# A change to a kernel

A Trainium2 kernel in raw Bass. Each change is traced through the code before it is run; then its result is given, and at the end why.

## The inputs

From the reference program:

~~~python
D_MODEL = 1024
BATCH = 1
SEQ = 256
DEPTH = 2
N_EVEN = (DEPTH + 1) // 2
N_ODD = DEPTH // 2
HEAD_DIM = 64
CONV_W = 3
A_W = D_MODEL // 2
B_W = D_MODEL - A_W
POOL_WINDOWS = (2, 4, 8, 16)
N_POOL = len(POOL_WINDOWS)
POOL_G = B_W // N_POOL
EV_IN_W = 3 * A_W + B_W
MIX_W = A_W + B_W
H_FOX = D_MODEL // (2 * HEAD_DIM)
H_MOBA = D_MODEL // (2 * HEAD_DIM)
H_ATT = H_FOX + H_MOBA
ATT_W = H_ATT * HEAD_DIM
OD_IN_W = 3 * ATT_W + H_FOX
ATTN_SCALE = HEAD_DIM ** -0.5
FOX_Q_BLOCK = 128
MOBA_BLOCK = 256
MOBA_TOPK = 3
MOBA_Q_CHUNK = 32
T5_BUCKETS = 32
T5_MAX_DIST = 128
FORGET_BIAS_INIT = 2.0
D_FF = 2816
RMS_EPS = 1e-6
DEPTH_2 = 1
N_SB_HEADS = 8
N_DIFF_HEADS = 4
N_DIFF_MAPS = 2 * N_DIFF_HEADS
SB_WIDTH = N_SB_HEADS * HEAD_DIM
DIFF_V_DIM = 2 * HEAD_DIM
DIFF_WIDTH = N_DIFF_HEADS * DIFF_V_DIM
DIFF_QK_WIDTH = N_DIFF_MAPS * HEAD_DIM
MIX_WIDTH = SB_WIDTH + DIFF_WIDTH
IN_PROJ_WIDTH = 3 * SB_WIDTH + 2 * DIFF_QK_WIDTH + DIFF_WIDTH
CONV_WIDTH = 3
PLE_DIM = 256
def setup_inputs(seed=0):
    out = dict(first_inputs(seed))
    for name, value in second_inputs(seed + 1).items():
        if name != "x":
            out[name + "_2"] = value
    return out
def setup_inputs(seed=0):
    import zlib
    import numpy as np
    out = dict(_drawn_inputs(seed))
    spreads = {}
    factors = {'ffn_conv_b': 5.917,
     'lambda_q1_2': 6.802,
     'lambda_k1_2': 5.757,
     'lambda_q2_2': 171.904,
     'g_subln_2': 2.678,
     'conv_b_2': 4.535,
     'g_ple_2': 24.791,
     'lambda_k2_2': 64.0}
    for name, (base, spread) in spreads.items():
        noise = np.random.default_rng([zlib.crc32(name.encode()), seed]).standard_normal(out[name].shape)
        drawn = base * np.exp(spread * noise) if base else spread * noise
        out[name] = jnp.asarray(drawn.astype(out[name].dtype))
    for name, factor in factors.items():
        out[name] = (out[name] * factor).astype(out[name].dtype)
    return out
~~~

## The kernel

This version passes the check below. Parts that the changes do not touch are left out, as marked.

~~~python
import math
from contextlib import ExitStack
import concourse.bass as bass
import numpy as np
from concourse import mybir
P = 128
SEQ = 256
D = 1024
DC = D // P
FF = 2816
FC = FF // P
HALF = FC // 2
HD = 64
HEADS = 8
PAIRS = 8
PLE = 256 // P
RING = 4
SLOT = HALF * P
SPAN = 3 * P
TAPS = 3
EPS = 1e-6
NEG = -1e30
BUCKETS = 32
TABLE = 512
# ... lines 25 to 30 stand in the diff
LAMBDA_INIT = 0.8 - 0.6 * math.exp(0.0)
PHASES = [("even_in", 4, DC), ("even_out", 2, DC), ("up0", 11, DC), ("down0", 4, HALF),
          ("qkv0", 6, DC), ("out0", 2, DC), ("up1", 11, DC), ("down1", 4, HALF),
          ("qkv1", 6, DC), ("out1", 2, DC), ("up2", 11, DC), ("down2", 4, HALF),
          ("ple", 2, DC + PLE)]
POOL_SLOTS = {name: ((), ()) for name, _, _ in PHASES}
POOL_SLOTS |= {"even_in": ((2,), ()), "out0": ((0, 2), ()), "out1": ((0, 2), ())}
POOL_SLOTS |= {name: ((), (0, 2)) for name in ("up0", "up1", "up2")}
WIDE = ("up0", "up1")
VECTORS = [("mix0", DC), ("ffn0", DC), ("mix1", DC), ("ffn1", DC), ("attn2", DC), ("ffn2", DC),
           ("ple", DC), ("final", DC), ("even_taps", TAPS * 4), ("pool_scale", POOLS),
# ... lines 42 to 48 left out
def build_program(nc, streams, x_in, p_in, vectors_in, pool_in, gate_in, rel_in, onehot_in, count_in, out):
# ... lines 50 to 90 left out
    with ExitStack() as ctx:
        def sb(name, shape, dt=f32):
            return ctx.enter_context(nc.sbuf_tensor(name, shape, dt))
        def sem(name):
            return ctx.enter_context(nc.semaphore(name))
        h = sb("h", [P, DC, SEQ])
        xs = sb("xs", [P, DC, 2, SEQ], f32r)
        ys = sb("ys", [P, FC, 2, SEQ], f32r)
        ps = sb("ps", [P, PLE, 2, SEQ], f32r)
        raw = sb("raw", [P, RING, SLOT])
        wh = sb("wh", [P, RING, SLOT], f32r)
        wl = sb("wl", [P, RING, SLOT], f32r)
        qkv = sb("qkv", [P, 3 * DC, SEQ])
        bias = sb("bias", [P, HEADS + 1, SEQ])
        work = sb("work", [P, 5, 2 * SPAN])
        rstd = sb("rstd", [P, SEQ])
        acc = sb("acc", [P, SEQ])
        mid_acc = sb("mid_acc", [P, SEQ])
        mid_rstd = sb("mid_rstd", [P, SEQ])
        vec = sb("vec", [P, VECTOR_COLUMNS])
        gate_w = sb("gate_w", [P, DC, HEADS])
        gate_s = sb("gate_s", [P, 2, DC, HEADS], f32r)
        ident = sb("ident", [P, P])
        ones = sb("ones", [P, P])
        neg_tri = sb("neg_tri", [P, P])
        neg_ones = sb("neg_ones", [P, P])
        ident_r = sb("ident_r", [P, P], f32r)
        not_past_r = sb("not_past_r", [P, P], f32r)
        sel = sb("sel", [P, HEADS, P], f32r)
        fcum = sb("fcum", [P, SEQ])
        neg_fcum = sb("neg_fcum", [P, 2, SEQ], f32r)
        row_max = sb("row_max", [P, 2, 4])
        row_sum = sb("row_sum", [P, 2, 4])
        row_inv = sb("row_inv", [P, 2, 4])
        row_forget = sb("row_forget", [P, 2, HEADS])
        diff = sb("diff", [P, 4, SEQ])
        lam = sb("lam", [P, 10])
        token_rstd = sb("token_rstd", [P, 2])
# ... lines 129 to 134 stand in the diff
        pool_w = early[:, 1024:1024 + POOLS * P].rearrange("p (g d) -> p g d", g=POOLS)
        p_raw = early[:, 1536:1536 + PLE * SEQ].rearrange("p (c t) -> p c t", c=PLE)
        onehot = early[0:BUCKETS + 1, 2048:2048 + TABLE]
        rel = early[0:BUCKETS + 1, 2560:2560 + ROWS]
        table = early[0:ROWS, 3072:3072 + TABLE]
        not_past = early[:, 3584:3584 + P]
        sel_raw = early[:, 4096:4096 + HEADS * P].rearrange("p (a b) -> p a b", a=HEADS)
        def slot(n, a, b):
            return work[:, n, a:b]
        def two(n, width):
            return work[:, n, 0:2 * width].rearrange("p (c t) -> p c t", c=2)
# ... lines 146 to 166 left out
        psum = ctx.enter_context(nc.psum_tensor("psum", [P, 8, 512], f32))
        proj, aux = psum[:, 0:RING, :], psum[:, RING:2 * RING, :]
        QKV_BANKS = 3
        score_banks, turned_banks = psum[:, 3:5, :], psum[:, 5:7, :]
        spare_bank = psum[:, 6:7, 0:SEQ]
        out_bank, diff_stat = psum[:, 7, 0:SEQ], psum[:, 7, SEQ:2 * SEQ]
        gate_bank, forget_bank = psum[0:HEADS, 7, SEQ:2 * SEQ], psum[:, 6, SPAN + 2:SPAN + 2 + 2 * HEADS]
        token_bank = psum[:, 6, SPAN:SPAN + 2]
# ... lines 175 to 180 left out
        def qkv_bank(u):
            return psum[:, bank_use(u) % QKV_BANKS, 0:2 * SEQ if is_value(u) else SEQ]
        def scores_behind(kind, n):
            return n % 2 == 1 or kind == "stick"
        up_a, up_v = aux[:, 0:2, 0:SEQ], aux[:, 2:4, 0:SEQ]
        even_z, even_y, pool_y = aux[:, 0, 0:SEQ], aux[:, 1, 0:SEQ], aux[:, 2, 0:SEQ]
        def squares(n, parity):
            if n == 7:
                return last_square[:, parity:parity + 1, :]
            bank = (2 if n % 2 == 0 else RING) + parity
            return psum[:, bank:bank + 1, 0:SEQ]
        mid_square = aux[:, 0:2, 0:SEQ]
        stat, mid_stat = psum[:, 7, 0:SEQ], psum[:, 7, SEQ:2 * SEQ]
        last_stat, last_rows = psum[:, 4, SEQ:SEQ + 2], psum[:, 5, SEQ:2 * SEQ]
        raw_landed = [sem(f"raw_landed{s}") for s in range(RING)]
        x_landed = [sem(f"x_landed{n}") for n in range(4)]
        vectors_landed = sem("vectors_landed")
        pool_landed = sem("pool_landed")
        consts_landed = sem("consts_landed")
        hi_ready = sem("hi_ready")
        lo_ready = [sem(f"lo_ready{s}") for s in range(RING)]
        units_done = sem("units_done")
        bank_read = sem("bank_read")
        xh_ready = sem("xh_ready")
        xl_ready = sem("xl_ready")
        square_ready = sem("square_ready")
        square_used = sem("square_used")
        stat_ready = sem("stat_ready")
# ... lines 209 to 262 left out
        log1p_done = sem("log1p_done")
        soft_done = sem("soft_done")
        stick_done = sem("stick_done")
        diff_copied = sem("diff_copied")
        diff_sum = sem("diff_sum")
        diff_mean = sem("diff_mean")
        diff_guess = sem("diff_guess")
        diff_y = sem("diff_y")
        ple_in = sem("ple_in")
        ple_gate = sem("ple_gate")
        h_final = sem("h_final")
        gained = sem("gained")
# ... lines 275 to 280 stand in the diff
        def split_weights(q, s, width):
            if isinstance(q, int) and (q, s) in early_units:
                at = PAIRS * 2 * SEQ + s * 2 * DC * P
                return flat_ys[:, at:at + DC * P], flat_ys[:, at + DC * P:at + 2 * DC * P]
            return wh[:, s, 0:width], wl[:, s, 0:width]
        def unit_bank(name, i, s):
            if name == "out1" and isinstance(i, int) and i == 0 and s == RING - 1:
                return spare_bank
            return proj[:, s:s + 1, 0:SEQ]
        def column(name, m):
            if isinstance(m, int):
                return vec[:, COLUMN[name] + m:COLUMN[name] + m + 1]
            return vec[:, ds(m + COLUMN[name], 1)]
        def each_quad(engine, first, end, body, steps=None, per_quad=0):
            if end - first < 2:
                for i in range(first, end):
# ... lines 297 to 299 left out
            with engine.Fori(first, end) as i:
                if steps:
                    steps.base, steps.n = (i - first) * per_quad + begun, 0
# ... lines 303 to 305 left out
            if steps:
                steps.base, steps.n = 0, begun + per_quad * (end - first)
# ... lines 308 to 320 left out
        def _(sp):
            def load_unit(name, i, s):
                tiles = tiles_of[name]
                sp.dma_start(raw[:, s, 0:tiles * P], streams[name][ds(i * RING + s, 1), :, :].rearrange("u p n -> p (u n)"))\
                  .then_inc(raw_landed[s], 16)
            for n in range(4):
                if n == 3:
                    load_unit("even_in", 0, 1)
                sp.dma_start(h[:, 2 * n:2 * n + 2, :], x_in[:, 2 * n:2 * n + 2, :]).then_inc(x_landed[n], 16)
                if n == 0:
                    sp.dma_start(vec[:, :], vectors_in).then_inc(vectors_landed, 16)
# ... lines 332 to 334 left out
            for tile, source in ((counts, count_in), (pool_w, pool_in)):
                sp.dma_start(tile, source).then_inc(pool_landed, 16)
            for name, quads, _ in PHASES:
                def load_quad(i):
                    q = i + base[name]
                    for s in range(RING):
                        sp.wait_ge(lo_ready[s], q)
                        load_unit(name, i, s)
                if name == "even_in":
                    load_quad(1)
                    for tile, source in ((p_raw, p_in), (onehot, onehot_in), (rel, rel_in), (gate_w[:, :, :], gate_in)):
                        sp.dma_start(tile, source).then_inc(consts_landed, 16)
                each_quad(sp, 2 if name == "even_in" else 0, quads, load_quad)
# ... lines 348 to 354 stand in the diff
        def _(pool):
            steps = Steps(pool, pool_step)
            def split_phase(name, first, end):
                tiles = tiles_of[name]
                def split_quad(i):
                    q = i + base[name]
                    for s in pool_slots(name, q):
                        pool.wait_ge(hi_ready, q * RING + s + 1)
                        high, low = split_weights(q, s, tiles * P)
                        nc.gpsimd.tensor_tensor(low, raw[:, s, 0:tiles * P], high.bitcast(f32), ALU.subtract)\
                          .then_inc(lo_ready[s], 1)
                if name in ("out0", "out1"):
                    for i in range(first, end):
                        split_quad(i)
                else:
                    each_quad(pool, first, end, split_quad)
# ... lines 371 to 373 left out
            def window_sum(j):
# ... lines 375 to 382 left out
                nc.gpsimd.tensor_tensor(source[:, PAD:2 * PAD], source[:, PAD:2 * PAD], counts[:, j, :], ALU.mult).then_inc(window_sums, 1)
# ... lines 384 to 387 left out
            nc.gpsimd.memset(ident[:, :], 0.0)
            steps(nc.gpsimd.memset(sel_raw, 0.0))
            split_phase("even_in", 1, 2)
            pick(ident[:, :], ALU.not_equal, 1.0, 0, [[-1, P]], 1)
# ... lines 392 to 396 left out
            pick(sel_raw, ALU.not_equal, HD ** 0.5, -HD, [[-1, HEADS], [0, P]], 1).then_inc(masks_ready, 1)
            window_sum(2)
            window_sum(3)
            for name, quads, _ in PHASES[1:]:
                if name == "out1":
                    pool.wait_ge(mid_ready, 1)
                    for m in range(DC):
                        steps(nc.gpsimd.tensor_scalar(h[:, m, :], h[:, m, :], column("mid", m), None, ALU.mult))
                        nc.gpsimd.tensor_tensor(h[:, m, :], h[:, m, :], mid_rstd[:, :], ALU.mult).then_inc(h_scaled, 1)
                first, others = POOL_SLOTS[name]
                if first:
# ... lines 408 to 413 stand in the diff
            def round_unit(q, s, tiles):
                act.wait_ge(raw_landed[s], (q + 1) * 16)
                if not isinstance(q, int) or q >= 1 and (q, s) not in early_units:
                    act.wait_ge(units_done, q * RING + s - 3)
                nc.scalar.activation(split_weights(q, s, tiles * P)[0], raw[:, s, 0:tiles * P], ACT.Copy).then_inc(hi_ready, 1)
            def round_ahead(name, i, s):
                target, q = ahead(name, i, s)
                if target:
                    round_unit(q, s, tiles_of[target])
            def phase(name, body):
                last = quads_of[name] - 1
# ... lines 425 to 430 left out
            def norm_chunk(n, m, parity):
                wait_square(n, m)
                nc.scalar.activation(xs[:, ds(m, 1), 0, :], h[:, ds(m, 1), :], ACT.Identity,
                                     scale=column(VECTORS[n][0], m)).then_inc(xh_ready, 1)
                if n == MID:
                    nc.scalar.activation(mid_square[:, parity:parity + 1, :], h[:, ds(m, 1), :], ACT.Square, scale=column("mid", m))
                square_chunk(n, m, parity)
            def norm_root(n):
                nc.scalar.preload_act_table(ACT.Sqrt)
                act.wait_ge(stat_ready, n + 1)
                if n == MID:
                    act.wait_ge(mid_mean, 1)
                    nc.scalar.activation(root, mid_sum, ACT.Sqrt).then_inc(root_ready, 1)
                    nc.scalar.activation(mid_rms, stat, ACT.Sqrt, bias=eps[:, :], scale=1.0 / D).then_inc(mid_root, 1)
                else:
                    nc.scalar.activation(root, stat, ACT.Sqrt, bias=eps[:, :], scale=1.0 / D).then_inc(root_ready, 1)
            nc.scalar.preload_act_table(ACT.Identity)
            act.wait_ge(vectors_landed, 16)
            for n in range(4):
# ... lines 450 to 452 left out
                for m in (2 * n, 2 * n + 1):
                    nc.scalar.activation(xs[:, m, 0, :], h[:, m, :], ACT.Identity, scale=column("mix0", m)).then_inc(xh_ready, 1)
# ... lines 455 to 459 left out
            def copy_pooled(j):
                act.wait_ge(units_done, RING * j + 1)
                nc.scalar.activation(pool_raw, proj[:, 0, 0:SEQ], ACT.Copy).then_inc(pooled_in, 1)
# ... lines 463 to 465 left out
            def side_input():
                act.wait_ge(consts_landed, 4 * 16)
                nc.scalar.activation(gate_s[:, 0, :, :], gate_w[:, :, :], ACT.Copy)
                nc.scalar.activation(ps[:, :, 0, :], p_raw, ACT.Copy).then_inc(ph_ready, 1)
                act.wait_ge(lam_kept, 1)
                nc.scalar.activation(lam[:, 2:4], lam[:, 8:10], ACT.Exp).then_inc(lam_exp, 1)
            def round_ys(chunk, source, scale=1.0, func=ACT.Copy):
                nc.scalar.activation(ys[:, chunk, 0, :], source, func, scale=scale).then_inc(yh_ready, 1)
            for j in range(quads_of["even_in"]):
# ... lines 475 to 482 left out
                round_ys(2 * j + 1, pool_y, scale=column("pool_scale", j), func=ACT.Identity)
# ... lines 484 to 487 left out
            def residual_out(name, n):
                def body(i):
                    for s in range(RING):
                        final = final_unit(name, i, s)
                        if not final and not is_early(name, i, s):
# ... lines 493 to 495 left out
                        if final:
                            round_ahead(name, i, s)
                phase(name, body)
            def residual_down(name, n):
                def body(i):
                    for s in range(RING):
                        final = final_unit(name, i, s)
                        if not final:
# ... lines 504 to 507 left out
                        if final:
                            round_ahead(name, i, s)
                phase(name, body)
            def up(name, layer, func, chunks, both):
                taps, bias_name = f"taps{layer}", f"bias{layer}"
                def copy_high(name, i, s):
                    if name in WIDE:
                        act.wait_ge(units_done, (i + base[name]) * RING + s + 1)
                        nc.scalar.activation(high_sums[:, s % 2, :], proj[:, s, 0:SEQ], ACT.Copy).then_inc(high_copied, 1)
                def last_tap(target, padded, chunk):
                    nc.scalar.activation(target, padded[:, 2:2 + SEQ], ACT.Identity, bias=column(bias_name, chunk),
                                         scale=column(taps, chunk + 2 * chunks)).then_inc(conv_begun, 1)
                def round_product(p, c):
                    act.wait_ge(inner_ready, p + (layer * FC + 1))
                    nc.scalar.activation(ys[:, ds(p, 1), 0, :], up_a[:, c:c + 1, :], ACT.Copy).then_inc(yh_ready, 1)
# ... lines 523 to 547 left out
            def attention(layer, name, out_name):
                order = pairs[layer]
                def log1p(n):
                    N = PAIRS * layer + n
                    act.wait_ge(relu_done, stick_before(N) + 1)
                    steps(nc.scalar.activation(stick_l, score_banks[:, :, 0:SPAN], ACT.Abs, scale=HD ** -0.5))
                    steps(nc.scalar.activation(stick_l, stick_l, ACT.Exp, scale=-1.0))
                    nc.scalar.activation(stick_l, stick_l, ACT.Ln, bias=1.0).then_inc(log1p_done, 1)
                def softmax_exp(n):
# ... lines 557 to 559 left out
                    for half in range(2):
                        for b, (a, z) in enumerate(((0, P), (P, SPAN))):
                            at = 2 * b + half
                            last = nc.scalar.activation(e[:, half, a:z], e[:, half, a:z], ACT.Exp, scale=-1.0,
# ... lines 564 to 566 left out
                def copy_turned(n):
# ... lines 568 to 571 left out
                    if order[n][0] == "stick":
                        nc.scalar.activation(probs_t[n % 2], score_banks[:, :, 0:SPAN], ACT.Exp, scale=HD ** -0.5)\
                          .then_inc(stick_done, 1)
                    else:
                        m = 1 if order[n][0] == "diff" else 2
                        nc.scalar.activation(probs_t[n % 2][:, 0:m, :], turned_banks[:, 0:m, 0:SPAN], ACT.Copy)\
                          .then_inc(turned_read, 1)
                def read_values(g):
# ... lines 580 to 582 left out
                    for b in range(2):
                        last = nc.scalar.activation(qkv[:, u - 1:u + 3:3, b * P:(b + 1) * P],
                                                    qkv_bank(u)[:, b * SEQ:(b + 1) * SEQ].rearrange("p (c d) -> p c d", c=2),
                                                    ACT.Identity, scale=token_rstd[:, b:b + 1])
                    last.then_inc(values_read, 1)
                def round_out(n):
# ... lines 589 to 595 left out
                    nc.scalar.activation(diff_o[n % 2], out_bank, ACT.Copy)
                    nc.scalar.activation(diff_sq, out_bank, ACT.Square).then_inc(diff_copied, 1)
                def diff_root(n):
                    act.wait_ge(diff_mean, n + 1)
                    steps(nc.scalar.activation(diff_r, diff_x, ACT.Ln))
                    nc.scalar.activation(diff_r, diff_r, ACT.Exp, scale=-0.5).then_inc(diff_guess, 1)
# ... lines 602 to 605 left out
                def gate_logs():
                    act.wait_ge(fgate_in, 1)
                    steps(nc.scalar.activation(gate_l, gate_z, ACT.Abs))
                    steps(nc.scalar.activation(gate_l, gate_l, ACT.Exp, scale=-1.0))
# ... lines 610 to 646 left out
            for first, rows in ((0, 2 * HEADS), (2 * HEADS, 2)):
                act.dma_start(toeplitz_dram[first:first + rows],
                              bass.AP(table_dram.tensor, first * TABLE + P - 1, [[TABLE, rows], [-1, P], [1, SEQ]]))\
                   .then_inc(toeplitz_out, 16)
            act.wait_ge(masks_ready, 1)
            nc.scalar.activation(ident_r[:, :], ident[:, :], ACT.Copy)
            nc.scalar.activation(not_past_r[:, :], not_past, ACT.Copy)
            nc.scalar.activation(sel[:, :, :], sel_raw, ACT.Copy).then_inc(masks_rounded, 1)
# ... lines 655 to 663 left out
            residual_out("out0", 3)
            norm_root(3)
            load_bias(1)
            up("up1", 1, ACT.Silu, FC, False)
            residual_down("down1", 4)
            norm_root(4)
            nc.scalar.preload_act_table_set("natural_log_exp_and_others")
            attention(1, "qkv1", "out1")
            residual_out("out1", 5)
            norm_root(5)
            up("up2", 2, ACT.Gelu_apprx_tanh, 2 * FC, True)
# ... lines 675 to 680 stand in the diff
                    round_ahead("ple", i, s)
# ... lines 682 to 696 stand in the diff
            def split_unit(q, s, tiles):
                dve.wait_ge(hi_ready, q * RING + s + 1)
                high, low = split_weights(q, s, tiles * P)
                nc.vector.tensor_tensor(low, raw[:, s, 0:tiles * P], high.bitcast(f32), ALU.subtract).then_inc(lo_ready[s], 1)
            def split_ahead(name, i, s):
                target, q = ahead(name, i, s)
                if target and s not in pool_slots(target, q):
                    split_unit(q, s, tiles_of[target])
            def phase(name, body, per_quad=0):
                last = quads_of[name] - 1
                each_quad(dve, 0, last, lambda i: body(i), steps, per_quad)
                body(last)
            def norm_low(n, m):
                dve.wait_ge(xh_ready, m + (DC * n + 1))
                nc.vector.scalar_tensor_tensor(xs[:, ds(m, 1), 1, :], h[:, ds(m, 1), :], column(VECTORS[n][0], m),
                                               xs[:, ds(m, 1), 0, :].bitcast(f32), ALU.mult, ALU.subtract).then_inc(xl_ready, 1)
# ... lines 713 to 718 left out
            def norm_scale(n):
                if n == MID:
                    dve.wait_ge(stat_ready, n + 1)
                    steps(nc.vector.tensor_scalar(mid_sum, stat, EPS / D, EPS * EPS, ALU.mult, ALU.add))
                    nc.vector.scalar_tensor_tensor(mid_sum, mid_stat, 1.0 / D, mid_sum, ALU.mult, ALU.add).then_inc(mid_mean, 1)
                dve.wait_ge(root_ready, n + 1)
                nc.vector.reciprocal(rstd[:, :], root).then_inc(rstd_ready, 1)
                dve.wait_ge(rstd_ready, n + 1)
            def scaled(out_ap, s, q):
                dve.wait_ge(units_done, q * RING + s + 1)
                return nc.vector.tensor_tensor(out_ap, proj[:, s, 0:SEQ], rstd[:, :], ALU.mult)
            def low_ys(chunk, source, name, count):
                dve.wait_ge(yh_ready, count + (ys_base[name] + 1))
                nc.vector.tensor_tensor(ys[:, chunk, 1, :], source, ys[:, chunk, 0, :].bitcast(f32), ALU.subtract)\
# ... lines 733 to 738 left out
            def tap(out_ap, padded, taps, chunk, chunks, k):
                return nc.vector.scalar_tensor_tensor(out_ap, padded[:, k:k + SEQ], column(taps, chunk + k * chunks), out_ap,
                                                      ALU.mult, ALU.add)
# ... lines 742 to 745 left out
            for part in range(2):
                nc.vector.tensor_copy(neg_fcum[:, part, :], mid_acc[:, :])
            dve.wait_ge(vectors_landed, 16)
            L = COLUMN["lambdas"]
            nc.vector.tensor_tensor(lam[:, 0:2], vec[:, L:L + 2], vec[:, L + 2:L + 4], ALU.mult).then_inc(lam_prod, 1)
# ... lines 751 to 770 left out
            def small_work():
                A, M = COLUMN["attn2"], COLUMN["mid"]
                nc.vector.tensor_tensor(vec[:, A:A + DC], vec[:, A:A + DC], vec[:, M:M + DC], ALU.mult)
                dve.wait_ge(ph_ready, 1)
                nc.vector.tensor_tensor(gate_s[:, 1, :, :], gate_w[:, :, :], gate_s[:, 0, :, :].bitcast(f32), ALU.subtract)
                nc.vector.tensor_tensor(ps[:, :, 1, :], p_raw, ps[:, :, 0, :].bitcast(f32), ALU.subtract).then_inc(ps_ready, 1)
                dve.wait_ge(table_sum, 1)
                nc.vector.tensor_scalar(table, aux[0:ROWS, 3, :], HD ** 0.5, None, ALU.mult).then_inc(table_ready, 1)
                dve.wait_ge(lam_exp, 1)
                steps(nc.vector.tensor_tensor(lam[:, 4:5], lam[:, 3:4], lam[:, 2:3], ALU.subtract))
                nc.vector.tensor_scalar(lam[:, 5:6], lam[:, 4:5], -LAMBDA_INIT, None, ALU.add)
                nc.vector.tensor_scalar(lam[:, 6:7], column("subln", 0), SUBLN_KEEP, None, ALU.mult)
            steps(nc.vector.tensor_tensor(rstd_squared, rstd[:, :], rstd[:, :], ALU.mult))
            for j in range(quads_of["even_in"]):
                dve.wait_ge(units_done, RING * j + 2)
                dve.wait_ge(pooled_in, j + 1)
                nc.vector.tensor_tensor(even_c, proj[:, 1, 0:SEQ], rstd_squared, ALU.mult).then_inc(bank_read, 2)
# ... lines 788 to 791 left out
                nc.vector.tensor_tensor(pool_u[:, PAD:PAD + SEQ], even_z, rstd[:, :], ALU.mult).then_inc(z_scaled, 1)
                dve.wait_ge(units_done, RING * j + 3)
                dve.wait_ge(bank_read, RING * j + 2)
                nc.vector.tensor_tensor(even_cv[:, 2:2 + SEQ], proj[:, 2, 0:SEQ], even_c, ALU.mult).then_inc(bank_read, 1)
                dve.wait_ge(bank_read, RING * j + 3)
                steps(nc.vector.tensor_scalar(even_y, even_cv[:, 2:2 + SEQ], column("even_taps", j + 2 * 4), None, ALU.mult))
# ... lines 798 to 802 left out
                nc.vector.tensor_tensor(even_y, even_y, even_b, ALU.mult).then_inc(even_ready, 1)
                dve.wait_ge(window_sums, j + 1)
                sums = pool_b if j % 2 else pool_a
                nc.vector.scalar_tensor_tensor(pool_y, sums[:, PAD:PAD + SEQ], 1.0 / (2 << j), pool_u[:, PAD:PAD + SEQ],
                                               ALU.mult, ALU.subtract).then_inc(windowed, 1)
# ... lines 808 to 811 left out
                nc.vector.scalar_tensor_tensor(ys[:, 2 * j + 1, 1, :], pool_y, column("pool_scale", j),
                                               ys[:, 2 * j + 1, 0, :].bitcast(f32), ALU.mult, ALU.subtract).then_inc(ys_ready, 1)
# ... lines 814 to 819 left out
            def residual_out(name, n):
                clear_acc()
                def body(i):
                    q = i + base[name]
                    for s in range(RING):
# ... lines 825 to 828 left out
                        final = final_unit(name, i, s)
                        if not final and not is_early(name, i, s):
# ... lines 831 to 834 left out
                        if final:
                            split_ahead(name, i, s)
                phase(name, body)
            def residual_down(name, n):
                clear_acc()
                def body(i):
# ... lines 841 to 843 left out
                    for c in range(2):
# ... lines 845 to 851 left out
                        final = final_unit(name, i, 2 + c)
                        if not final:
# ... lines 854 to 857 left out
                        if final:
                            split_ahead(name, i, 3)
                phase(name, body, 2)
            def up(name, layer, chunks, both):
# ... lines 862 to 864 left out
                def product(p, c, value_unit):
# ... lines 866 to 870 left out
                    nc.vector.tensor_tensor(up_a[:, c, :], up_s[:, c, :], up_v[:, c, :], ALU.mult).then_inc(inner_ready, 1)
                def low_product(p, c):
                    dve.wait_ge(yh_ready, p + (ys_base[name] + 1))
                    nc.vector.tensor_tensor(ys[:, ds(p, 1), 1, :], up_a[:, c:c + 1, :], ys[:, ds(p, 1), 0, :].bitcast(f32),
                                            ALU.subtract).then_inc(ys_ready, 1)
# ... lines 876 to 903 left out
            def attention(layer, name, out_name):
                order = pairs[layer]
                def read_out(u):
                    dve.wait_ge(units_done, base[name] * RING + u + 1)
                    final = u == 3 * PAIRS - 1
                    if final:
                        dve.wait_ge(values_read, PAIRS // 2 * (layer + 1))
                    at = u - 1 if u % 6 > 3 else u
                    nc.vector.tensor_tensor(qkv[:, at, :], qkv_bank(u), rstd[:, :], ALU.mult).then_inc(bank_read, 1 + PAIRS if final else 1)
# ... lines 913 to 917 left out
                def logits(n):
# ... lines 919 to 927 left out
                    for half in range(2):
                        b = bias[:, HEADS if kind == "fox" else 2 * (c - 4) + half, :]
                        for block, (a, z, first) in enumerate(((0, P, P), (P, SPAN, 0))):
                            at = 2 * block + half
                            last = nc.vector.tensor_tensor_reduce(e[:, half, a:z], S[:, half, a:z], b[:, first:SEQ], -HD ** -0.5,
                                                                  -NEG, ALU.add, ALU.min, row_max[:, n % 2, at:at + 1])
                    if kind == "fox":
# ... lines 935 to 937 left out
                        steps(nc.vector.tensor_tensor(top, top, forget, ALU.subtract))
                        last = nc.vector.tensor_tensor(top, top, forget, ALU.add)
                    last.then_inc(logits_done, 1)
                def normalise(n):
# ... lines 942 to 944 left out
                    steps(nc.vector.reciprocal(inv, row_sum[:, n % 2, :]))
                    spans = ((0, P), (P, SPAN))
                    if order[n][0] != "diff":
                        for half in range(2):
                            for b, (a, z) in enumerate(spans):
                                at = 2 * b + half
                                last = nc.vector.tensor_scalar(e[:, half, a:z], e[:, half, a:z], inv[:, at:at + 1], None, ALU.mult)
                        last.then_inc(norm_done, 1)
                        return
                    for b in range(2):
                        at = 2 * b + 1
                        last = nc.vector.tensor_scalar(inv[:, at:at + 1], inv[:, at:at + 1], lam[:, 5:6], None, ALU.mult)
                    steps(last)
                    for b, (a, z) in enumerate(spans):
                        last = nc.vector.tensor_scalar(e[:, 1, a:z], e[:, 1, a:z], inv[:, 2 * b + 1:2 * b + 2], None, ALU.mult)
                    steps(last)
                    for b, (a, z) in enumerate(spans):
                        last = nc.vector.scalar_tensor_tensor(e[:, 0, a:z], e[:, 0, a:z], inv[:, 2 * b:2 * b + 1], e[:, 1, a:z],
                                                              ALU.mult, ALU.add)
# ... lines 964 to 970 left out
                def softplus(n):
# ... lines 972 to 974 left out
                    nc.vector.scalar_tensor_tensor(e, stick_l, HD ** 0.5, e, ALU.mult, ALU.add).then_inc(soft_done, 1)
                def diff_mean_square(n):
                    dve.wait_ge(diff_sum, n + 1)
                    nc.vector.tensor_scalar(diff_x, diff_stat, 1.0 / P, EPS, ALU.mult, ALU.add).then_inc(diff_mean, 1)
                def diff_scale(n):
                    dve.wait_ge(diff_guess, n + 1)
                    steps(nc.vector.tensor_tensor(diff_t, diff_r, diff_r, ALU.mult))
                    steps(nc.vector.scalar_tensor_tensor(diff_t, diff_t, -0.5, diff_x, ALU.mult, ALU.mult))
                    steps(nc.vector.scalar_tensor_tensor(diff_t, diff_t, 1.5, diff_r, ALU.add, ALU.mult))
                    nc.vector.scalar_tensor_tensor(diff_o[n % 2], diff_o[n % 2], lam[:, 6:7], diff_t, ALU.mult, ALU.mult).then_inc(diff_y, 1)
                def is_diff(n):
                    return 0 <= n < PAIRS and order[n][0] == "diff"
                def forget_sums():
                    dve.wait_ge(fgate_log, 1)
                    dve.wait_ge(fgate_in, 1)
                    steps(nc.vector.scalar_tensor_tensor(gate_z, gate_z, 0.0, gate_l, ALU.min, ALU.subtract))
                    steps(nc.vector.tensor_tensor_scan(fcum[0:HEADS, :], mid_acc[0:HEADS, :], gate_z, 0.0, ALU.add, ALU.add))
                    high = neg_fcum[0:HEADS, 0, :]
                    nc.vector.tensor_scalar(neg_fcum[HD:HD + HEADS, 0, :], fcum[0:HEADS, :], -1.0, None, ALU.mult)
                    steps(nc.vector.tensor_scalar(high, fcum[0:HEADS, :], -1.0, None, ALU.mult))
                    for a in (0, HD):
                        last = nc.vector.scalar_tensor_tensor(neg_fcum[a:a + HEADS, 1, :], fcum[0:HEADS, :], -1.0, high.bitcast(f32),
                                                              ALU.mult, ALU.subtract)
                    last.then_inc(f_sums, 1)
                if layer == 0:
                    dve.wait_ge(fgate_sum, 1)
                    steps(nc.vector.tensor_tensor(gate_z, gate_bank, rstd[0:HEADS, :], ALU.mult))
                    nc.vector.tensor_scalar(gate_z, gate_z, vec[0:HEADS, COLUMN["gate_bias"]:COLUMN["gate_bias"] + 1], None, ALU.add)\
                      .then_inc(fgate_in, 1)
                for j in range(PAIRS + 2):
# ... lines 1005 to 1013 left out
                    if j == 1:
                        read_token_rstd()
                        if layer == 1:
                            dve.wait_ge(mid_root, 1)
                            nc.vector.reciprocal(mid_rstd[:, :], mid_rms).then_inc(mid_ready, 1)
# ... lines 1019 to 1078 left out
            for i in range(quads_of["ple"]):
                q = i + base["ple"]
                for s in range(RING):
                    m = i * RING + s
                    scaled(ple_z[:, m % 2, 0:SEQ], s, q).then_inc(ple_in, 1)
                    split_ahead("ple", i, s)
                    if m:
                        add_square(7, m - 1, (m - 1) % 2)
                    dve.wait_ge(ple_gate, m + 1)
                    nc.vector.tensor_tensor(ple_t[:, m % 2, 0:SEQ], aux[:, s, 0:SEQ], ple_s[:, m % 2, 0:SEQ], ALU.mult)\
                      .then_inc(bank_read, 1)
                    dve.wait_ge(bank_read, q * RING + s + 1)
                    nc.vector.tensor_tensor(h[:, m, :], h[:, m, :], ple_t[:, m % 2, 0:SEQ], ALU.add).then_inc(h_final, 1)
            dve.wait_ge(h_final, DC)
# ... lines 1093 to 1101 stand in the diff
        def _(pe):
            def wide_unit(q, s, inputs, tiles, start=True, stop=True, ready=None, read=None, bank=None):
                bank = proj[:, s if bank is None else bank, :]
                if tiles[0] == 0:
                    pe.wait_ge(lo_ready[s], q + 1)
                    if start and read is not None:
                        pe.wait_ge(bank_read, read)
                for n, t in enumerate(tiles):
                    if ready:
                        ready(t)
                    first, last = start and n == 0, stop and n == len(tiles) - 1
                    w = slice(t * P, (t + 1) * P)
                    nc.tensor.matmul(bank, wh[:, s, w], inputs(t), start=first, stop=False)
# ... lines 1115 to 1120 left out
            def unit(q, s, bank, inputs, tiles, start=True, stop=True, ready=None, read=None):
# ... lines 1122 to 1126 left out
                for n, t in enumerate(tiles):
# ... lines 1128 to 1130 left out
                    first, last = start and n == 0, stop and n == len(tiles) - 1
                    w = slice(t * P, (t + 1) * P)
                    nc.tensor.matmul(bank, high_w[:, w], high, start=first, stop=False)
# ... lines 1134 to 1183 left out
            def down_phase(name, ys_name):
                def quad(i):
                    q = i + base[name]
                    for s in range(RING):
                        b, c = divmod(s, 2)
                        first = isinstance(i, int) and i == 0 and c == 0
                        ready = (lambda t: pe.wait_ge(ys_ready, ys_base[ys_name] + b * HALF + t + 1)) if first else None
# ... lines 1191 to 1199 left out
            def attention(layer, name, out_name, n_norm):
# ... lines 1201 to 1216 left out
                def value_unit(u):
                    s, bank, first = u % RING, qkv_bank(u), u % 6 == 2
                    pe.wait_ge(lo_ready[s], q0 + u // RING + 1)
                    for i in range(DC // 2):
                        t, w = i + (0 if first else DC // 2), slice(i * SEQ, (i + 1) * SEQ)
                        for b in range(2):
                            tokens, sums = slice(b * P, (b + 1) * P), bank[:, b * SEQ:(b + 1) * SEQ]
                            nc.tensor.matmul(sums, xs[:, t, 0, tokens], wh[:, s, w], start=first and i == 0 and b == 0, stop=False,
                                             skip_group_check=True)
                            nc.tensor.matmul(sums, xs[:, t, 0, tokens], wl[:, s, w], start=False, stop=False, skip_group_check=True)
                            last = nc.tensor.matmul(sums, xs[:, t, 1, tokens], wh[:, s, w], start=False,
                                                    stop=not first and i == DC // 2 - 1, skip_group_check=True)
                    last.then_inc(units_done, 1)
                def turn_rstd():
                    pe.wait_ge(rstd_ready, n_norm + 1)
                    for b in range(2):
                        last = nc.tensor.matmul(token_bank[:, b:b + 1], rstd[:, b * P:(b + 1) * P], ident[:, 0:1], start=b == 0, stop=True,
                                                skip_group_check=True)
# ... lines 1235 to 1237 left out
                def scores(n):
# ... lines 1239 to 1250 left out
                    if kind == "stick":
                        for _, rows, bank in heads:
                            nc.tensor.matmul(bank[:, 0:SEQ], k[rows, 0:P], q[rows, :], start=True, stop=False, skip_group_check=True)
                        for _, rows, bank in heads:
                            nc.tensor.matmul(bank[:, SEQ:SPAN], k[rows, P:SEQ], q[rows, P:SEQ], start=False, stop=False,
                                             skip_group_check=True)
                        for _, _, bank in heads:
                            for block in (slice(0, P), slice(SEQ, SPAN)):
                                last = nc.tensor.matmul(bank[:, block], ident_r[:, :], not_past_r[:, :], start=False, stop=True,
                                                        skip_group_check=True)
                    else:
                        for _, rows, bank in heads:
                            nc.tensor.matmul(bank[:, 0:P], q[rows, 0:P], k[rows, 0:P], start=True, stop=False, skip_group_check=True)
                        for _, rows, bank in heads:
                            last = nc.tensor.matmul(bank[:, P:SPAN], q[rows, P:SEQ], k[rows, :], start=False, stop=kind != "fox",
                                                    skip_group_check=True)
                    if kind == "fox":
                        for part in range(2):
                            for half, rows, bank in heads:
                                nc.tensor.matmul(bank[:, 0:P], sel[rows, 2 * c + half, :], neg_fcum[rows, part, 0:P],
                                                 start=False, stop=False, skip_group_check=True)
                            for half, rows, bank in heads:
                                last = nc.tensor.matmul(bank[:, P:SPAN], sel[rows, 2 * c + half, :], neg_fcum[rows, part, :],
                                                        start=False, stop=part == 1, skip_group_check=True)
                    last.then_inc(s_done, 1)
                def turn(n):
                    N = PAIRS * layer + n
                    e = scores_sb[n % 2]
                    if order[n][0] == "stick":
                        pe.wait_ge(soft_done, stick_before(N) + 1)
                        for half in range(2):
                            bank = score_banks[:, half, :]
                            nc.tensor.matmul(bank[:, 0:SPAN], neg_tri[:, :], e[:, half, :], start=False, stop=False,
                                             skip_group_check=True)
                            last = nc.tensor.matmul(bank[:, P:SEQ], neg_ones[:, :], e[:, half, SEQ:SPAN], start=False, stop=True,
                                                    skip_group_check=True)
                    else:
# ... lines 1288 to 1294 left out
                        for half in range(1 if order[n][0] == "diff" else 2):
                            for b in range(3):
                                last = nc.tensor.transpose(turned_banks[:, half, b * P:(b + 1) * P], e[:, half, b * P:(b + 1) * P],
                                                           ident[:, :])
# ... lines 1299 to 1334 left out
                for j in range(1, PAIRS):
# ... lines 1336 to 1349 left out
                    if layer == 0 and j == FORGET_TURN:
                        pe.wait_ge(f_sums, 1)
                        pe.wait_ge(turned_read, FORGET_TURN - 1)
                        for b in range(2):
                            last = nc.tensor.transpose(forget_bank[:, b * HEADS:(b + 1) * HEADS], fcum[0:HEADS, b * P:(b + 1) * P],
                                                       ident[0:HEADS, 0:HEADS])
# ... lines 1356 to 1395 left out
            def forget_gates():
                pe.wait_ge(ps_ready, 1)
                for t in range(DC):
                    for w, part in ((0, 0), (0, 1), (1, 0)):
                        last = nc.tensor.matmul(gate_bank, gate_s[:, w, t, :], xs[:, t, part, :],
                                                start=t == 0 and w + part == 0, stop=t == DC - 1 and w == 1)
# ... lines 1402 to 1454 left out
                    ready = (lambda t: pe.wait_ge(xl_ready, DC * 6 + t + 1)) if i == 0 and s == 0 else None
                    unit(q, s, slot_bank(s), from_xs, ALL, ready=ready, read=slot_read(q, s)).then_inc(units_done, 1)
                    if i == 0 and s == 0:
                        statistics(6)
            pe.wait_ge(square_used, DC * 8 - 1)
            for b in range(2):
                nc.tensor.matmul(last_stat[:, b:b + 1], acc[:, b * P:(b + 1) * P], ones[:, 0:1], start=b == 0, stop=False,
                                 skip_group_check=True)
            pe.wait_ge(square_ready, DC * 8)
            for b in range(2):
                last = nc.tensor.matmul(last_stat[:, b:b + 1], squares(7, 1)[:, 0, b * P:(b + 1) * P], ones[:, 0:1], start=False, stop=True,
                                        skip_group_check=True)
# ... lines 1467 to 1474 stand in the diff
    m, _, k, _ = tiles.shape
    return np.ascontiguousarray(tiles.reshape(m, P, split, k // split, P).transpose(0, 2, 1, 3, 4)).reshape(m * split, P, -1)
def projection_units(w, pairs):
    plain = weight_units(w, range(w.shape[1] // P))
    rows = w.reshape(2, DC // 2, P, w.shape[1] // P, P)
    units = []
    for a, b in zip(pairs[0::2], pairs[1::2]):
        values = rows[:, :, :, [a[2], b[2]], :].transpose(0, 2, 1, 3, 4).reshape(2, P, -1)
        units += [plain[a[0]], plain[a[1]], values[0], values[1], plain[b[0]], plain[b[1]]]
    return np.ascontiguousarray(np.stack(units))
def channel_columns(v):
    return np.ascontiguousarray(v.reshape(-1, P).T)
def distance_bucket():
# ... lines 1488 to 1492 left out
    rows = np.zeros((BUCKETS + 1, TABLE), np.float32)
    rows[bucket, np.arange(TABLE)] = 1.0
    rows[BUCKETS, dist < 0] = NEG
    return rows
def kernel(**inputs):
# ... lines 1498 to 1514 left out
    arrays["qkv0"] = projection_units(a["od_w_in"][0][:, :3 * D], [[part * DC + c for part in range(3)] for c in late_pairs])
    arrays["out0"] = weight_units(a["od_w_out"][0][late_first], natural)
    arrays["qkv1"] = projection_units(a["w_in_2"][0], [[kind + 4 * part + c for part in range(3)] for kind in (12, 0) for c in range(4)])
# ... lines 1518 to 1524 left out
    by_name = {
        "mix0": a["mix_norm_g"][0], "ffn0": a["ffn_norm_g"][0], "mix1": a["mix_norm_g"][1], "ffn1": a["ffn_norm_g"][1],
        "attn2": a["g_attn_2"], "ffn2": a["g_ffn_2"], "ple": a["g_ple_2"], "final": a["g_final_2"],
# ... lines 1528 to 1554 left out
~~~

## The check

Each version is built for the chip and then run in the instruction-level simulator with its race detector on. The run must end, and the outputs must be finite and agree with the reference within bounds. A version can fail by a data race, a semaphore race, a deadlock, NaN or inf, wrong values, a read of memory that it has not written, or a refusal by the build. The simulator fills memory that was never written with NaN and refuses most reads of bytes that still belong to an earlier tile.

## Change 1, to the kernel above

~~~diff
--- before.py
+++ after.py
@@ -25,6 +25,7 @@
 ROWS = 2 * HEADS + 2
 POOLS = 4
 STORE = 2
+LAST_POOL = 6
 FORGET_TURN = 3
 WARM_UP = 18
 SUBLN_KEEP = 1.0 - (0.8 - 0.6 * math.exp(0.0))
@@ -129,6 +130,7 @@
         eps = sb("eps", [P, 1])
         last_root = sb("last_root", [P, 2])
         last_rstd = sb("last_rstd", [P, 2])
+        last_parts = sb("last_parts", [P, 2, 2], f32r)
         PAD = 16
         early = qkv[:, :, :].rearrange("p c t -> p (c t)")
         counts = early[:, 0:POOLS * PAD].rearrange("p (g t) -> p g t", g=POOLS)
@@ -275,6 +277,8 @@
         last_rooted = sem("last_rooted")
         last_scale = sem("last_scale")
         last_spread = sem("last_spread")
+        rows_copied = sem("rows_copied")
+        pool_out = sem("pool_out")
         out_ready = sem("out_ready")
         stored = sem("stored")
         flat_ys = ys[:, :, :, :].rearrange("p c a t -> p (c a t)")
@@ -348,7 +352,10 @@
             def store(first, end):
                 sp.dma_start(out[:, first:end, :], h[:, first:end, :]).then_inc(stored, 16)
             for first in range(0, DC, STORE):
-                sp.wait_ge(out_ready, first + STORE)
+                if first >= LAST_POOL:
+                    sp.wait_ge(pool_out, first + STORE - LAST_POOL)
+                else:
+                    sp.wait_ge(out_ready, first + STORE)
                 store(first, first + STORE)
             sp.wait_ge(stored, 16 * (DC // STORE))
         @block.gpsimd
@@ -408,6 +415,10 @@
                     split_phase(name, 0, 1)
                 if others:
                     split_phase(name, 1, quads)
+            pool.wait_ge(rows_copied, 1)
+            for m in range(LAST_POOL, DC):
+                pool.wait_ge(gained, m + 1)
+                nc.gpsimd.tensor_tensor(h[:, m, :], h[:, m, :], rstd[:, :], ALU.mult).then_inc(pool_out, 1)
         @block.scalar
         def _(act):
             steps = Steps(act, act_step)
@@ -675,6 +686,8 @@
             residual_down("down2", 6)
             norm_root(6)
             nc.scalar.preload_act_table(ACT.Sigmoid)
+            def gain(m):
+                nc.scalar.activation(h[:, m, :], h[:, m, :], ACT.Identity, scale=column("final", m)).then_inc(gained, 1)
             for i in range(quads_of["ple"]):
                 for s in range(RING):
                     m = i * RING + s
@@ -682,15 +695,20 @@
                     act.wait_ge(ple_in, m + 1)
                     nc.scalar.activation(ple_s[:, m % 2, 0:SEQ], ple_z[:, m % 2, 0:SEQ], ACT.Sigmoid).then_inc(ple_gate, 1)
                     if m == DC - 1:
+                        gain(m - 1)
                         nc.scalar.preload_act_table(ACT.Sqrt)
                         act.wait_ge(square_ready, DC * 8)
+                        gain(m)
                     else:
                         act.wait_ge(h_final, m + 1)
                         wait_square(7, m)
                         square_chunk(7, m, m % 2)
-                    nc.scalar.activation(h[:, m, :], h[:, m, :], ACT.Identity, scale=column("final", m)).then_inc(gained, 1)
+                        if m < DC - 2:
+                            gain(m)
             act.wait_ge(stat_ready, 8)
             nc.scalar.activation(last_root[:, :], last_stat, ACT.Sqrt, bias=eps[:, :], scale=1.0 / D).then_inc(last_rooted, 1)
+            act.wait_ge(last_spread, 1)
+            nc.scalar.activation(rstd[:, :], last_rows, ACT.Copy).then_inc(rows_copied, 1)
         @block.vector
         def _(dve):
             steps = Steps(dve, dve_step)
@@ -1093,9 +1111,12 @@
             dve.wait_ge(square_used, DC * 8 - 1)
             nc.vector.tensor_tensor(squares(7, 1)[:, 0, :], h[:, DC - 1, :], h[:, DC - 1, :], ALU.mult).then_inc(square_ready, 1)
             dve.wait_ge(last_rooted, 1)
-            nc.vector.reciprocal(last_rstd[:, :], last_root[:, :]).then_inc(last_scale, 1)
+            steps(nc.vector.reciprocal(last_rstd[:, :], last_root[:, :]))
+            steps(nc.vector.tensor_copy(last_parts[:, 0, :], last_rstd[:, :]))
+            nc.vector.tensor_tensor(last_parts[:, 1, :], last_rstd[:, :], last_parts[:, 0, :].bitcast(f32), ALU.subtract)\
+              .then_inc(last_scale, 1)
             dve.wait_ge(last_spread, 1)
-            for m in range(DC):
+            for m in range(LAST_POOL):
                 dve.wait_ge(gained, m + 1)
                 nc.vector.tensor_tensor(h[:, m, :], h[:, m, :], last_rows, ALU.mult).then_inc(out_ready, 1)
         @block.tensor
@@ -1467,8 +1488,9 @@
             last.then_inc(stat_ready, 1)
             pe.wait_ge(last_scale, 1)
             for b in range(2):
-                last = nc.tensor.matmul(last_rows[:, b * P:(b + 1) * P], last_rstd[:, b:b + 1].to_broadcast([P, P]), ident[:, :],
-                                        start=True, stop=True)
+                for part in range(2):
+                    last = nc.tensor.matmul(last_rows[:, b * P:(b + 1) * P], last_parts[:, part, b:b + 1].to_broadcast([P, P]), ident_r[:, :],
+                                            start=b + part == 0, stop=part == 1, skip_group_check=True)
             last.then_inc(last_spread, 1)
 def weight_units(w, order, split=1):
     tiles = w.reshape(-1, P, w.shape[1] // P, P).transpose(2, 1, 0, 3)[order]
~~~

### Trace

1. The hunks, in order.
 - `LAST_POOL = 6`: a constant.
 - `last_parts`, SBUF `[P, 2, 2]` f32r, 16 bytes per partition.
 - Semaphores `rows_copied` and `pool_out`.
 - SP store loop: the last pair waits on `pool_out` instead of `out_ready`.
 - Pool tail: `h[:, 6]` and `h[:, 7]` multiplied by `rstd`.
 - ACT: `gain(m)` helper; `gain(6)` moved into the `m == 7` trip, `gain(7)` after the `square_ready` wait; a new copy of `last_rows` (PSUM bank 5, columns 256..511) into `rstd`.
 - DVE: reciprocal split into high and low parts in `last_parts`; the final loop shortened to m = 0..5.
 - PE: four f32r matmuls into `last_rows` with `ident_r`, in place of two f32 ones.

2. Store counts. `first` takes 0, 2, 4, 6. The first three wait `out_ready` at 2, 4, 6, and DVE now increments it six times. At `first = 6` the wait is `pool_out >= 6 + 2 - 6 = 2`, and Pool increments twice. `stored` still reaches 64. The counts close.

3. Do the `gained` counts still name the right chunk? For m = 0..5 the else branch runs `gain(m)`, giving 1..6. At m = 6 the test `m < DC - 2` is false, so nothing is issued. At m = 7 `gain(6)` gives 7 and `gain(7)` gives 8. One ACT queue issues them, which the Trainium skill calls strict FIFO. Pool waits 7 and 8, DVE waits 1..6. The mapping holds.

4. Is `h[:, 6]` final, and no longer needed raw, when `gain(6)` overwrites it? ACT passed `act.wait_ge(h_final, m + 1)` with 7 in the previous trip, and its own `square_chunk(7, 6, 0)` is ahead in that queue. DVE's trip for m = 7 writes only `h[:, 7]`. For `gain(7)`, `square_ready >= 64` needs DVE's increment on the multiply of `h[:, 7]` by itself, itself behind `dve.wait_ge(h_final, DC)`. `gain(6)` is ordered after DVE's write of `h[:, 6]`, and `gain(7)` after DVE's accesses to `h[:, 7]`. Identity is filler in every activation set, so the table switch does not disturb it.

5. High and low parts. `steps(...)` wraps the reciprocal and the `tensor_copy`, the same idiom that orders DVE's dependent chains elsewhere. The copy rounds into f32r, and the subtraction reads that high part through `bitcast(f32)`. Shapes are `[P, 2]` throughout. `last_scale` is incremented by the last of the three, and PE waits for 1. Every byte of `last_parts` is therefore written before its first read.

6. The matmuls. The stationary operand is a broadcast column `[P, P]` and the moving operand is `ident_r`, `[P, P]` f32r, written by ACT long before. Output column n becomes the part for token b*128 + n on every partition. For b = 0, part = 0, start is true and clears the bits of bank 5; part = 1 adds. For b = 1, part = 0, start is false and its columns have clear bits, so they are overwritten; part = 1 adds. A second start would not be needed. `last_stat` is in bank 4 and is not cleared. Values are right to the split precision.

7. May ACT overwrite `rstd`? Its remaining DVE readers are the `scaled(...)` calls of the ple phase. The last increments `ple_in` to 8, which ACT has waited for, and `last_spread` lies behind `last_scale`, issued later by DVE. Pool reads `rstd` only after `rows_copied`. No stale reader remains among the printed lines.

8. Pool operands. `h` and `rstd` are SBUF, so the ban on PSUM for this engine is respected; that is why the copy exists. Chunks 6 and 7 are disjoint from DVE's 0..5. No cycle: Pool waits on ACT, ACT on PE's `last_spread`, PE on DVE's `last_scale`, DVE on `last_rooted`, and none of those waits on Pool's tail. Space grows by 16 bytes.

9. What else touches bank 5 when ACT copies it? ACT runs
 `act.wait_ge(last_spread, 1)` then `nc.scalar.activation(rstd[:, :], last_rows, ACT.Copy)`.
 DVE runs `dve.wait_ge(last_spread, 1)` and then, for m = 0..5, `dve.wait_ge(gained, m + 1)` and a multiply that reads `last_rows`. All eight `gained` increments were issued by ACT ahead of the `last_root` activation, and `last_rooted` is behind DVE's reciprocal. The `gained` waits are thus already met and give no delay.

10. So one increment releases both engines. ACT reads bank 5, 256 columns on all 128 partitions, while DVE reads the same bytes six times over. DVE does not wait for `rows_copied`, and ACT does not wait for `out_ready`. Data alone is unharmed in an ordinary memory, since both accesses are reads. In PSUM that does not close it: the Trainium skill's PSUM page says a ScalarE read with a VectorE read on one bank and quadrant raises the collision error, and that colliding reads mostly return wrong data.

11. Could timing separate them? Both are released by the same event; by the VectorE page's table each read of 256 fp32 elements lasts hundreds of nanoseconds. DVE's six multiplies cover the span of ACT's copy. Before the change only DVE read `last_rows`, so this pairing is new. Elsewhere `log1p` waits `relu_done` before ACT reads `score_banks`, which does not by itself prove how the detector counts two reads.

12. Weighing. Counts, values, operand legality and the SBUF orderings between engines traced above close. The one fault is the unordered pair of reads of bank 5 by ACT and DVE, which overlaps on any ordinary schedule. The remaining doubt is whether the simulator reports two reads of one bank; if it does not, the version should pass. The forecast is a PSUM bank conflict at ACT's copy of `last_rows` against DVE's final multiplies.

Verdict before the run: it fails with a data race (chance of passing: 42 in 100).

### Result

The version failed with a data race.

~~~text
PsumBankConflict: PSUM bank conflict (core 0): DVE READ(psum) and the earlier Activation READ(psum) both use PSUM bank 5, partitions 0-31, and nothing orders them: the earlier instruction is Activation instruction #881 and engine DVE is only synchronized with Activation instructions through #880.
Prior Instruction I-2389 : ACT Activation wait:S[last_spread]>=1 out=[dt.float32@rstd_set:[[256, 128], [1, 256]]] in=[dt.float32@psum_set+2816:[[4096, 128], [1, 256]], 0, 1, 0] func=ActivationFunctionType.Copy  update:S[rows_copied]++1
Current Instruction I-4577 : DVE TensorTensor wait:S[gained]>=1 out=[dt.float32@h_set:[[2048, 128], [1, 256]]] in=[dt.float32@h_set:[[2048, 128], [1, 256]], dt.float32@psum_set+2816:[[4096, 128], [1, 256]]] op=AluOpType.mult  update:S[out_ready]++1
~~~

## Trying a fix

Step 10 found it: Activation #881, copying `last_rows` (`psum_set+2816`, bank 5), and DVE's `gained>=1` multiply share only `last_spread`; DVE knows ACT through #880. DVE must wait for `rows_copied`, which orders all six multiplies after the copy and keeps Pool's share.

~~~diff
--- before.py
+++ after.py
@@ -1116,5 +1116,5 @@
             nc.vector.tensor_tensor(last_parts[:, 1, :], last_rstd[:, :], last_parts[:, 0, :].bitcast(f32), ALU.subtract)\
               .then_inc(last_scale, 1)
-            dve.wait_ge(last_spread, 1)
+            dve.wait_ge(rows_copied, 1)
             for m in range(LAST_POOL):
                 dve.wait_ge(gained, m + 1)
~~~

ACT increments `rows_copied` only on completing the copy, itself behind `last_spread`, so DVE's reads come after both the copy and PE's writes. No later ACT access to bank 5 is printed. The semaphore gets one increment and both consumers wait for 1; no cycle, space or value changes. Remaining doubt is a hidden fault in Pool's tail or the split matmuls' accuracy, neither of which the stopped run confirmed. Chance of passing: 91 in 100.

The patched version passed the check.

The pass confirms that DVE's wait for `rows_copied` removes the unordered pair and that no second fault lay behind it in this check; the patched version was not run on a chip. The patch cures the fault. It gives up any overlap of DVE's six multiplies with ACT's copy, while Pool's share of chunks 6 and 7 and the split matmuls stay. No other printed place needs the same mend.

## Why change 1 failed

The deciding rule is on the Trainium skill's PSUM page: two engines may not use one bank and quadrant at the same time, even when both only read, so their accesses need an order, different banks or different quadrants. Before the change, the DVE multiply was the only printed reader of `last_rows`, and its wait for PE's increment was enough.

A chip is at risk too if the two reads overlap: on trn2 such a pair raises `PSUM_COLLISION`.

The trace in hindsight. The forecast was right, and by the real cause. Step 10 decided it, and step 9 had already shown that the `gained` waits give no delay.

One clause of step 9 is reversed: it puts `last_rooted` behind DVE's reciprocal, but the code has DVE run `dve.wait_ge(last_rooted, 1)` before the reciprocal. The step's conclusion stands, since all eight `gained` increments precede `last_rooted` in ACT's queue. Step 4 rests partly on the left-out body of `square_chunk`, and step 5 on the left-out body of `steps`. The overlap that steps 11 and 12 assert is an estimate, since no timing was shown; the message needs only the missing order.

The doubt left in steps 11 and 12, whether the checker reports two reads of one bank, is settled: it does. Step 12 names one fault only, and the patched version, which differs in that order alone, passed.

To carry over. When a change gives a second engine its own read of a PSUM result, check that the new read and every access of that bank and quadrant by another engine, read or write, are ordered, or move one of them to another bank or quadrant; a shared producer semaphore does not order two readers.
